# A change to a kernel

A Trainium2 kernel in Tile for eight cores. Each change is traced through the code before it is run; then its result is given, and at the end why.

## The inputs

From the reference program:

~~~python
D_MODEL = 1024
BATCH = 1
SEQ = 512
DEPTH = 1
CHUNK = 64
EPS = 1e-6
A_HEADS = 8
A_DK = 128
A_DV = 256
CONV_W = 4
B_HEADS = 4
B_DK = 256
B_DV = 512
ROPE_BASE = 10000.0
D_FF = 4 * D_MODEL
A_QK = A_HEADS * A_DK
A_V = A_HEADS * A_DV
B_QK = B_HEADS * B_DK
B_V = B_HEADS * B_DV
IN_SIZES = (A_QK, A_QK, A_V, A_V, A_HEADS, A_HEADS, B_QK, B_QK, B_V, B_V, D_MODEL, D_MODEL)
D_IN = sum(IN_SIZES)
kernel_name = "hybrid_gdn_retention_sandwich_block"
_drawn_inputs = setup_float32
def setup_float32(seed: int = 0) -> dict:
    key = jax.random.key(0)
    ks = jax.random.split(key, 16)
    L = DEPTH
    def nrm(k, shape, fan_in):
        return jax.random.normal(k, shape, jnp.float32) * fan_in ** -0.5
    def gain(k, shape):
        return 1.0 + 0.05 * jax.random.normal(k, shape, jnp.float32)
    x = jax.random.normal(ks[0], (BATCH, SEQ, D_MODEL), jnp.float32)
    dt = jnp.exp(jax.random.uniform(ks[8], (L, A_HEADS), jnp.float32,
                                    minval=math.log(1e-3), maxval=math.log(1e-1)))
    dt_bias = dt + jnp.log(-jnp.expm1(-dt))
    a_log = jnp.log(jax.random.uniform(ks[9], (L, A_HEADS), jnp.float32, minval=1.0, maxval=16.0))
    return {
        "x": x,
        "norm_mix_pre": gain(ks[1], (L, D_MODEL)),
        "norm_mix_post": gain(ks[2], (L, D_MODEL)),
        "norm_mlp_pre": gain(ks[3], (L, D_MODEL)),
        "norm_mlp_post": gain(ks[4], (L, D_MODEL)),
        "w_in": nrm(ks[5], (L, D_MODEL, D_IN), D_MODEL),
        "conv_a": nrm(ks[6], (L, CONV_W, 2 * A_QK + A_V), CONV_W),
        "a_log": a_log,
        "dt_bias": dt_bias,
        "norm_a": gain(ks[7], (L, A_DV)),
        "norm_b": gain(ks[10], (L, B_V)),
        "w_br_a": nrm(ks[11], (L, A_V, D_MODEL), A_V),
        "w_br_b": nrm(ks[12], (L, B_V, D_MODEL), B_V),
        "w_out": nrm(ks[13], (L, D_MODEL, D_MODEL), D_MODEL),
        "w_up": nrm(ks[14], (L, D_MODEL, D_FF), D_MODEL),
        "w_down": nrm(ks[15], (L, D_FF, D_MODEL), D_FF),
    }
def setup_float32(seed=0):
    import zlib
    import numpy as np
    out = dict(_drawn_inputs(seed))
    spreads = {}
    factors = {}
    for name, (base, spread) in spreads.items():
        noise = np.random.default_rng([zlib.crc32(name.encode()), seed]).standard_normal(out[name].shape)
        drawn = base * np.exp(spread * noise) if base else spread * noise
        out[name] = __import__('jax').numpy.asarray(drawn.astype(out[name].dtype))
    for name, factor in factors.items():
        out[name] = (out[name] * factor).astype(out[name].dtype)
    return out
def setup_inputs():
    return {k: jnp.asarray(v).astype(jnp.bfloat16) for k, v in setup_float32(0).items()}
~~~

## The kernel

This version passes the check below. Parts that the changes do not touch are left out, as marked.

~~~python
import math
import ml_dtypes
import numpy as np
import concourse.bass as bass
from concourse import mybir
BF = mybir.dt.bfloat16
F32 = mybir.dt.float32
ACT = mybir.ActivationFunctionType
ALU = mybir.AluOpType
GROUP = [list(range(8))]
P = 128
T = 512
D = 1024
KT = 8
EPS = 1e-6
O_QA, O_KA, O_VA, O_ZA, O_BD = 0, 1024, 2048, 4096, 6144
O_QB, O_KB, O_VB, O_GB, O_GA, O_GBB = 6160, 7184, 8208, 10256, 12304, 13328
def input_shard_spec():
    c = ("core_a", "core_b", "hbm")
    return {
# ... lines 21 to 23 left out
        "w_down": (None, c, None),
    }
def _shared_tables():
    idx = np.arange(P)
    eye = np.eye(P, dtype=np.float32)
    incl = (idx[:, None] <= idx[None, :]).astype(np.float32)
    strict = (idx[:, None] > idx[None, :]).astype(np.float32)
    levels = []
    s = 1
    while s < P:
# ... lines 34 to 36 left out
        levels.append((same & up & lo).astype(np.float32))
        s *= 2
    half = np.arange(0, 256, 2, dtype=np.float32)
    inv = np.float32(10000.0) ** (-half / np.float32(256.0))
    ang = inv[:, None] * np.arange(T, dtype=np.float32)[None, :]
    blk = (idx[:, None] % 32 == idx[None, :] % 32).astype(np.float32)
    col = np.arange(32)
    fold = [((idx[:, None] % 16) + 16 * b == col[None, :]).astype(np.float32) for b in range(2)]
# ... lines 45 to 59 stand in the diff
    out = outs[0]
    bf_np = _shared_tables()
    core_np = _core_tables()
# ... lines 63 to 69 stand in the diff
        tc.sbuf_pool(name="act", bufs=1) as ap,
        tc.sbuf_pool(name="tmp", bufs=2) as tp,
        tc.psum_pool(name="pj", bufs=3) as pj,
        tc.psum_pool(name="sm", bufs=5) as sm,
    ):
        def table(name):
            return tc.keep_in_program_order(nc.scalar.preload_act_table_set(name))
        xin = ap.tile([P, 4, D], BF, name="xin", tag="ysa")
        idt = cp.tile([P, P], BF, name="idt")
        vst = cp.tile([52, P], BF, name="vst")
        vrow = lambda nm: ins[nm][0, :].rearrange("(a b) -> a b", b=P)
        nc.scalar.preload_act_table_set("natural_log_exp_and_others")
        for t in range(4):
            nc.sync.dma_start(out=xin[:, t, :], in_=ins["x"][0, t * P : (t + 1) * P, :])
            if t == 1:
                nc.sync.dma_start(out=idt[:], in_=d_bf[:, 0:P])
# ... lines 86 to 93 stand in the diff
        win = ins["w_in"][0].rearrange("(k p) c -> p k c", p=P)
        def load_w(name, off, n):
            t = wp.tile([P, KT, n], BF, name=name, tag=name)
            nc.sync.dma_start(out=t[:], in_=win[:, :, bass.ds(off, n)])
            return t
        w_bd = wp.tile([P, KT, 16], BF, name="w_bd")
        nc.sync.dma_start(out=w_bd[:], in_=win[:, :, O_BD : O_BD + 16])
        w_ka = load_w("w_ka", pid * 128 + O_KA, 128)
        nc.sync.dma_start(out=adt[:, 0, :], in_=ins["a_log"][0:1, :].broadcast_to([P, 8]))
        nc.sync.dma_start(out=adt[:, 1, :], in_=ins["dt_bias"][0:1, :].broadcast_to([P, 8]))
        nc.sync.dma_start(out=vst[48:50, :], in_=vrow("norm_a"))
        nc.sync.dma_start(out=vst[50:52, :], in_=ins["norm_b"][0, bass.ds(pid * 256, 256)].rearrange("(a b) -> a b", b=P))
        nc.sync.dma_start(out=core[:], in_=d_core[bass.ds(pid, 1), :, :].rearrange("o p s -> (o p) s"))
        bf = cp.tile([P, 9 * P], BF, name="bfc")
        nc.sync.dma_start(out=bf[:], in_=d_bf[:, P : 10 * P])
        incl_bf = bf[:, 0:P]
        lvl = [bf[:, (2 + i) * P : (3 + i) * P] for i in range(7)]
        nc.sync.dma_start(out=vst[8:16, :], in_=vrow("norm_mix_post"))
        nc.sync.dma_start(out=vst[16:24, :], in_=vrow("norm_mlp_pre"))
# ... lines 113 to 129 stand in the diff
        wq = cp.tile([P, 256], BF, name="wq")
        for q in range(4):
            nc.sync.dma_start(out=wq[32 * q : 32 * q + 32, :], in_=ins["norm_mlp_post"][0:1, q * 256 : (q + 1) * 256].broadcast_to([32, 256]))
        def load_rows(name, src, tag):
            t = wp.tile([P, 2, D], BF, name=name, tag=tag)
            nc.sync.dma_start(out=t[:], in_=src.rearrange("(k p) c -> p k c", p=P))
            return t
        w_bra = []
        for h in range(2):
            t = wp.tile([P, 1, D], BF, name=f"w_bra{h}", tag=("w_ka", "w_qa")[h])
            nc.sync.dma_start(out=t[:, 0, :], in_=ins["w_br_a"][0, h * P : (h + 1) * P, :])
# ... lines 141 to 155 stand in the diff
        nc.vector.memset(ones_f[:], 1.0)
        mhalf = cp.tile([P, 4], F32, name="mhalf")
        nc.vector.memset(mhalf[:], -0.5)
        id4 = ident.unsqueeze(1).broadcast_to([P, 4, P])
        fc = cp.tile([P, 4 * P], F32, name="fc")
        nc.gpsimd.tensor_copy(fc[:, 0 : 2 * P], bf[:, 0 : 2 * P])
        nc.gpsimd.tensor_copy(fc[:, 2 * P : 3 * P], ident)
# ... lines 163 to 166 left out
        vec = cp.tile([P, 52], F32, name="vec")
        v_mix_pre, v_mix_post, v_mlp_pre, v_mlp_post = (vec[:, 8 * i : 8 * i + 8] for i in range(4))
        c_q, c_k = vec[:, 32:40:2], vec[:, 33:40:2]
        c_v = (vec[:, 40:48:2], vec[:, 41:48:2])
        v_na, v_nb = vec[:, 48:50], vec[:, 50:52]
        def rstd(dst, src, n):
            nc.scalar.activation(dst, src, ACT.Ln, bias=EPS, scale=1.0 / n)
            nc.scalar.activation(dst, dst, ACT.Exp, scale=-0.5)
        xnT = ap.tile([P, KT, T], BF, name="xnT", tag="xn")
        xps = {}
        def evac_x(h):
            c = slice(h * 256, h * 256 + 256)
            for jj in (0, 3, 1, 2):
                src = xps[h, jj]
# ... lines 181 to 200 left out
        MANUAL = {mybir.EngineType.Activation, mybir.EngineType.DVE, mybir.EngineType.PE}
        with tc.manual_schedule(engines=MANUAL):
# ... lines 203 to 212 left out
                    xps[h, jj] = (pj if late else sm).tile([P, 2, 256], F32, name=f"xps{h}{jj}", tag="pj" if late else "sm")
# ... lines 214 to 226 left out
        def g_proj(w, c0, done):
            ps = pj.tile([P, T], F32, name="ps", tag="pj")
            for k in range(KT):
                nc.tensor.matmul(ps[:], w[:, k, c0 : c0 + P], xnT[:, k, :], start=(k == 0), stop=(k == KT - 1))
                if k in (1, 3, 5):
                    yield
            done(ps)
            yield
        clock = [0]
        queue = []
        def defer(n, fn):
            queue.append((clock[0] + n, len(queue), fn))
# ... lines 239 to 245 left out
        def pump(n):
            for _ in range(n):
                flush()
                next(fill, None)
                clock[0] += 1
        def conv_taps(taps, eng):
            dg = tp.tile([P, 4, P], BF, name="cdg")
            for j in range(4):
                eng.tensor_scalar(dg[:, j, :], ident, taps[:, j : j + 1], None, ALU.mult)
            return dg
        def evac_raw(ps):
            raw = tp.tile([P, T + 4], BF, name="rawb")
            nc.vector.memset(raw[:, 0:4], 0.0)
            nc.scalar.copy(raw[:, 4:], ps[:])
            return raw
        def g_conv(raw, dg):
            acc = pj.tile([P, T], F32, name="ps", tag="pj")
            for j in range(4):
                nc.tensor.matmul(acc[:], dg[:, j, :], raw[:, j + 1 : j + 1 + T], start=(j == 0), stop=(j == 3))
                if j == 1:
                    yield
# ... lines 267 to 272 stand in the diff
            sq = tp.tile([P, T], BF, name="sq")
            nc.scalar.activation(sq[:], src2, ACT.Square, scale=0.5)
            return sq
        def l2_sum(sq):
            ps = sm.tile([P, 4], F32, name="l2s", tag="sm")
            for n in range(4):
                nc.tensor.matmul(ps[:, n : n + 1], sq[:, n * P : (n + 1) * P], ones_bf[:, 0:1], start=True, stop=True)
            r = tp.tile([P, 4], F32, name="l2r")
            nc.vector.tensor_scalar(r[:], ps[:], EPS, None, ALU.add)
            r2 = tp.tile([P, 4], F32, name="l2r2")
            nc.gpsimd.tensor_tensor(r2[:], r[:], mhalf[:], ALU.pow)
            return r2
        def l2_diag(r2, scale):
            dg = tp.tile([P, 4, P], BF, name="l2d")
            for n in range(4):
                nc.vector.tensor_scalar(dg[:, n, :], ident, r2[:, n : n + 1], 0.5 * scale, ALU.mult, ALU.mult)
            return dg
        def l2_mul(dst, src2, dg):
            pb = sm.tile([P, T], F32, name="l2b", tag="sm")
            nc.tensor.matmul(pb[:], ones_bf[:], dg[:].rearrange("p a b -> p (a b)"), start=True, stop=True)
            nc.vector.tensor_tensor(dst, src2, pb[:], ALU.mult)
# ... lines 294 to 297 left out
        vT = ap.tile([P, 2, T], BF, name="vT")
# ... lines 299 to 302 left out
        gsB = ap.tile([P, 2, T], BF, name="gsB")
        gsA = ap.tile([P, 2, T], BF, name="gsA")
        gate = ap.tile([P, 8, 2, 2, 32], BF, name="gate", tag="qbT")
        gate_r = ap.tile([P, 8, 2, 2, 32], BF, name="gate_r")
        og = ap.tile([P, 4, 2, P], F32, name="og")
        sqa = ap.tile([P, 4, 2, P], BF, name="sqa")
        ysa = None
        ysb = ap.tile([P, 2, 8, KT, 32], BF, name="ysb", tag="ysb")
        yra = ap.tile([P, 2, 8, KT, 32], BF, name="yra", tag="yra")
        yrb = ap.tile([P, 2, 8, KT, 32], BF, name="yrb", tag="yrb")
# ... lines 313 to 317 left out
        ha = ap.tile([P, 2, 2, 256], BF, name="ha")
        hb = ap.tile([P, 2, T], BF, name="hb")
        hnab = cp.tile([P, 4], F32, name="hnab")
        def collective(stream, dst, src, **kw):
            with tc.collective(replica_groups=GROUP, shared_outs=[dst], sems=1, stream=stream) as cc:
                (recv,) = cc.sems
                inc = cc.remote_dma_broadcast_einops(dst, src, remote_sem=recv, **kw)
                cc.wait_inc(recv, inc, acquire=[dst])
        def filler():
            box = {}
            def gate_silu(dst):
                def fin(ps):
                    e = tp.tile([P, T], F32, name="sil_e")
                    nc.scalar.activation(e[:], ps[:], ACT.Tanh, scale=0.5)
                    def post():
# ... lines 333 to 357 stand in the diff
                    nc.tensor.transpose(vtps[:, n, h * P : (h + 1) * P], vT[:, h, n * P : (n + 1) * P], ident)
            for n in range(4):
# ... lines 360 to 366 stand in the diff
                nc.tensor.matmul(aps[:, n, :], kT[:, n * P : (n + 1) * P], qT[:, n * P : (n + 1) * P], start=True, stop=True)
            nc.vector.tensor_tensor(at[:], aps[:], dT[:], ALU.mult)
# ... lines 369 to 403 stand in the diff
                    nc.tensor.matmul(ps[:], xnT[:, k, t * P : (t + 1) * P], w_vb[:, k, :], start=(k == 0), stop=(k == KT - 1))
                    if k == 3:
# ... lines 406 to 412 stand in the diff
                ps = pj.tile([P, T], F32, name="ps", tag="pj")
                for k in range(2):
                    nc.tensor.matmul(ps[:, 0:n_], kbT[:, k, t * P : (t + 1) * P], qbT[:, k, t * P :], start=(k == 0), stop=(k == 1))
                pt = ap.tile([P, T], BF, name=f"pT{t}", tag=f"pT{t}")
# ... lines 417 to 423 stand in the diff
                for t in range(4):
                    nc.tensor.matmul(ps[:, t * P :], vb[:, t, h * P : (h + 1) * P], pT[t][:, 0 : T - t * P], start=(t == 0), stop=(t == 3), skip_group_check=True)
                sq = tp.tile([P, T], BF, name="sq")
                nc.scalar.activation(sq[:], ps[:], ACT.Square)
# ... lines 428 to 448 stand in the diff
                for jj in range(2):
                    for k in range(2):
                        nc.tensor.matmul(ps[:, jj, :], w[k][:, (j + jj) * P : (j + jj + 1) * P], src[k], start=(k == 0), stop=(k == 1))
                o = ys[:, hf, :, j : j + 2, :].rearrange("p s j t -> p j s t")
                i = ps[:].rearrange("p j (s t) -> p j s t", s=8)
                if j % 4 == 0:
                    nc.vector.tensor_copy(o, i)
                else:
                    nc.scalar.copy(o, i)
                yield
            collective(f"{nm}{hf}", yr[:, hf].rearrange("p r j t -> p r (j t)"), ys[:, hf].rearrange("p s j t -> p s (j t)"), rearrange="R p S f -> S p R f")
        def chain():
            v1ps = sm.tile([P, 52], BF, name="v1ps", tag="sm")
            nc.tensor.transpose(v1ps[:], vst[:], ident[0:52, 0:52])
            kps = pj.tile([P, T], F32, name="ps", tag="pj")
# ... lines 464 to 466 left out
            taps["k"] = conv_taps(c_k, nc.vector)
            hs = ap.tile([P, 4], F32, name="hs")
            tmp8 = ap.tile([P, 2, 8], F32, name="tmp8")
            nc.vector.tensor_tensor(tmp8[:], adt[:], sel.unsqueeze(1).broadcast_to([P, 2, 8]), ALU.mult)
# ... lines 471 to 473 left out
            raw = evac_raw(kps)
# ... lines 475 to 482 left out
            nc.vector.tensor_tensor(
                bdm[:], bd[:].rearrange("p t (a h) -> p t a h", a=2),
                sel.unsqueeze(1).unsqueeze(1).broadcast_to([P, 4, 2, 8]), ALU.mult)
            nc.vector.tensor_reduce(bsel[:], bdm[:], mybir.AxisListType.X, ALU.add)
            zz = ap.tile([P, 4], F32, name="zz")
            nc.vector.tensor_scalar(zz[:], bsel[:, :, 1], hs[:, 1:2], None, ALU.add)
# ... lines 489 to 492 left out
            nc.scalar.activation(th[:], bsel[:, :, 0], ACT.Exp, scale=-1.0)
            nc.scalar.activation(za_[:], za_[:], ACT.Exp, scale=-1.0)
            nc.scalar.activation(za_[:], za_[:], ACT.Ln, bias=1.0)
            yield 1
            c1 = g_conv(raw, taps["k"])
            next(c1)
            beta = ap.tile([P, 4], F32, name="beta")
            nc.vector.tensor_scalar(th[:], th[:], 1.0, None, ALU.add)
            nc.vector.reciprocal(beta[:], th[:])
            nc.vector.tensor_scalar(hbeta[:], beta[:], 0.5, None, ALU.mult)
            dB = ap.tile([P, 4, P], BF, name="dB")
            for n in range(4):
                nc.gpsimd.tensor_scalar(dB[:, n, :], ident, beta[:, n : n + 1], None, ALU.mult)
            try:
# ... lines 507 to 513 stand in the diff
            gS = ap.tile([P, 4, P], F32, name="gS", tag="gS")
            for n in range(4):
                nc.vector.tensor_scalar(gS[:, n, :], strict_f, g[:, n : n + 1], None, ALU.mult)
            yield 2
            silu2(kc[:], acck, ek)
            sqk = l2_sq(kc[:])
            gps = sm.tile([P, 12], F32, name="gps", tag="sm")
# ... lines 521 to 525 left out
            dps = sm.tile([P, 4, P], F32, name="dps", tag="sm")
# ... lines 527 to 533 left out
            nc.vector.tensor_tensor(dT[:], dT[:], incl_bf.unsqueeze(1).broadcast_to([P, 4, P]), ALU.mult)
# ... lines 535 to 570 left out
            X = tp.tile([P, 4, P], BF, name="X")
# ... lines 572 to 578 left out
            for i in range(1, 7):
# ... lines 580 to 587 left out
                if i < 6:
                    xps_ = sm.tile([P, 4, P], F32, name="xps_", tag="sm")
                    mm4(xps_, XT, W)
                    X = tp.tile([P, 4, P], BF, name="X")
# ... lines 592 to 603 left out
            S = None
            for n in range(4):
# ... lines 606 to 608 left out
                if S is not None:
                    nc.tensor.matmul(vn_ps[:], wT[:, n, :], S[:], start=False, stop=True)
                vn = tp.tile([P, 256], BF, name="vn")
# ... lines 612 to 614 left out
                if n < 3:
                    s_ps = sm.tile([P, 256], F32, name="s_ps", tag="sm")
                    nc.tensor.matmul(s_ps[:], kd[:, n, :], vn[:], start=True, stop=True)
                    Sn = tp.tile([P, 256], BF, name="S")
                    if S is None:
                        nc.vector.tensor_copy(Sn[:], s_ps[:])
                    else:
                        nc.vector.scalar_tensor_tensor(Sn[:], S[:], ge[:, 8 + n : 9 + n], s_ps[:], ALU.mult, ALU.add)
                o_ps = sm.tile([P, 2, P], F32, name="o_ps", tag="sm")
                for h in range(2):
                    nc.tensor.matmul(o_ps[:, h, :], vn[:, h * P : (h + 1) * P], at[:, n, :], start=True, stop=(S is None))
                    if S is not None:
                        nc.tensor.matmul(o_ps[:, h, :], S[:, h * P : (h + 1) * P], qe[:, c], start=False, stop=True)
                for h in range(2):
                    nc.vector.scalar_tensor_tensor(og[:, n, h, :], o_ps[:, h, :], hnab[:, h : h + 1], gsA[:, h, c], ALU.mult, ALU.mult)
# ... lines 630 to 654 stand in the diff
                if isinstance(n, str):
                    while n not in done:
# ... lines 657 to 677 stand in the diff
        ln2 = ap.tile([P, 2], F32, name="ln2")
        s22 = ap.tile([P, 2], F32, name="s22")
        def bc(w):
            return w.unsqueeze(2).broadcast_to([P, KT, 32])
        def mid(hf):
            ts = slice(hf * 32, hf * 32 + 32)
            mg = []
            for g_, yr in ((0, yra), (1, yrb)):
                ps = pj.tile([P, KT, 32], F32, name="ps", tag="pj")
                for r in range(8):
                    nc.tensor.matmul(ps[:], ident, yr[:, hf, r, :, :], start=(r == 0), stop=(r == 7))
# ... lines 689 to 697 stand in the diff
                    nc.tensor.matmul(mps[:, j, :], w_out[:, k, j * P : (j + 1) * P], mm[:, k, :], start=(k == 0), stop=(k == KT - 1))
            sq = tp.tile([P, KT, 32], BF, name="nsq", tag="XT")
            nc.scalar.activation(sq[:], mps[:], ACT.Square)
            t1 = tp.tile([P, KT, 32], F32, name="nt1", tag="ra")
            nc.vector.tensor_tensor(t1[:], mps[:], bc(v_mix_post), ALU.mult)
            t2 = tp.tile([P, KT, 32], F32, name="nt2", tag="rb")
            nc.vector.tensor_tensor(t2[:], t1[:], bc(v_mlp_pre), ALU.mult)
            yield
            nps = sm.tile([P, 32], F32, name="nps", tag="sm")
            for j in range(KT):
                nc.tensor.matmul(nps[:], ones_bf[:], sq[:, j, :], start=(j == 0), stop=(j == KT - 1))
            rr = tp.tile([P, 32], F32, name="nr")
            rstd(rr[:], nps[:], D)
            rb = rr[:].unsqueeze(1).broadcast_to([P, KT, 32])
            t3 = tp.tile([P, KT, 32], F32, name="nt3", tag="l2d")
            nc.vector.tensor_tensor(t3[:], t2[:], rb, ALU.mult)
# ... lines 714 to 719 stand in the diff
        def token_major(hf):
            ts = slice(hf * 32, hf * 32 + 32)
            ps = sm.tile([P, 256], F32, name="xtp", tag="sm")
            for j in range(KT):
                q = j // 2
                nc.tensor.matmul(ps[32 * q : 32 * q + 32, (j % 2) * P : (j % 2 + 1) * P], x1[:, j, ts], ident_f, start=True, stop=True)
            nc.vector.tensor_copy(x1t[:, hf, :], ps[:])
# ... lines 727 to 738 stand in the diff
            ff = []
            for f in range(0, 4, 2):
                ps = pj.tile([P, 2, 256], F32, name="ps", tag="pj")
                for i in range(2):
                    for k in range(KT):
                        nc.tensor.matmul(
                            ps[:, i, :].rearrange("p (r t) -> p r t", r=8), w_up[f // 2][:, k, i * P : (i + 1) * P],
                            hr[:, hf, :, k, :], start=(k == 0), stop=(k == KT - 1))
                rl = tp.tile([P, 2, 256], F32, name="rl", tag="sil_e")
                nc.vector.tensor_scalar(rl[:], ps[:], 0.0, None, ALU.max)
                for i in range(2):
                    t = ap.tile([P, 2, P], BF, name=f"ff{hf}{f + i}", tag=f"pT{f + i}" if hf == 0 else f"N{f + i}")
                    nc.scalar.activation(
                        t[:].rearrange("p b (s t) -> p s b t", s=8), rl[:, i, :].rearrange("p (s b t) -> p s b t", s=8, b=2), ACT.Square)
                    ff.append(t)
            yield
            for b in range(2):
                for ch in range(2):
                    ps = pj.tile([P, 512], F32, name="ps", tag="pj")
                    for f in range(4):
# ... lines 759 to 775 stand in the diff
            nc.scalar.activation(sr[:], tot[:], ACT.Ln, bias=EPS, scale=s22[:, hf : hf + 1])
            nc.scalar.activation(sr[:], sr[:], ACT.Exp, bias=ln2[:, hf : hf + 1], scale=-0.5)
            t1 = tp.tile([P, 256], F32, name="ft1", tag="cdg")
# ... lines 779 to 798 stand in the diff
~~~

## The check

Each version is built for the chip and then run in the instruction-level simulator with its race detector on. The run must end, and the outputs must be finite and agree with the reference within bounds. A version can fail by a data race, a semaphore race, a deadlock, NaN or inf, wrong values, a read of memory that it has not written, or a refusal by the build. The simulator fills memory that was never written with NaN and refuses most reads of bytes that still belong to an earlier tile. Tile gives a tile its slot at its first write; tiles of one tag take their slots in the order in which the code first writes them, while other ready work may be reordered; a deadlock over slots is found when the kernel is built. The race detector takes semaphore waits and drains, with what follows from them, as order. Queue order serves between TensorE's matmuls and transposes, except in the row-tile case below; on another engine it does not order a compute instruction's write after an earlier compute instruction's read, whatever the distance. It also counts as data races, when nothing orders them, two engines on one PSUM bank and 32-partition quadrant, reads included; two matmuls from different row tiles of one tiling mode into one bank and quadrant; and two Pool instructions in which different Q7 cores both read or both write the same 16 partitions, the cores being counted from each operand's start partition. A wait on an engine's compute instruction covers its earlier compute instructions. Most reads of SBUF or PSUM bytes last written under another tensor's name are refused, padding included.

## Change 1, to the kernel above

~~~diff
--- before.py
+++ after.py
@@ -45,15 +45,15 @@
     bf = np.concatenate([eye, incl, strict] + levels + [np.cos(ang), np.sin(ang), blk] + fold, axis=1)
     return bf.astype(ml_dtypes.bfloat16)
 def _core_tables():
-    tab = np.zeros((8, P, 8 + T + P), np.float32)
+    tab = np.zeros((8, P, 16 + T), np.float32)
     j = np.arange(P)[:, None]
     i = np.arange(T)[None, :]
     for c in range(8):
         h = c // 2
         lg = math.log1p(-(2.0 ** (-5.0 - h)))
         tab[c, :, c] = 1.0
-        tab[c, :, 8 : 8 + T] = np.exp(lg * np.abs(i - j)) * (i // 64 >= j // 64) / 16.0
-        tab[c, 2 * h : 2 * h + 2, 8 + T :] = 1.0
+        tab[c, :, 16:] = np.exp(lg * np.abs(i - j)) * (i // 64 >= j // 64) / 16.0
+        tab[c, :, 8 + 2 * h : 10 + 2 * h] = 1.0
     return tab
 def kernel(tc, ins, outs):
     nc = tc.nc
@@ -63,7 +63,8 @@
     d_bf = nc.inline_tensor(bf_np, name="tab_bf")
     d_core = nc.inline_tensor(core_np, name="tab_core")
     pid = nc.partition_id()
-    head = nc.snap(pid // 2) if hasattr(nc, "snap") else pid // 2
+    head = nc.snap(pid // 2)
+    qk_off = nc.snap((pid % 2) * 1024 + head * 256 + O_QB)
     with (
         tc.sbuf_pool(name="const", bufs=1) as cp,
         tc.sbuf_pool(name="wts", bufs=1) as wp,
@@ -86,8 +87,8 @@
         nc.sync.dma_start(out=vst[0:8, :], in_=vrow("norm_mix_pre"))
         ident = idt[:]
         adt = cp.tile([P, 2, 8], BF, name="adt")
-        core = cp.tile([P, 8 + T + P], F32, name="core")
-        sel, mask, pairm = core[:, 0:8], core[:, 8 : 8 + T], core[0:8, 8 + T :]
+        core = cp.tile([P, 16 + T], F32, name="core")
+        sel, pairm, mask = core[:, 0:8], core[:, 8:16], core[:, 16:]
         cv = ins["conv_a"][0]
         nc.gpsimd.dma_start(out=vst[32:40, :], in_=cv[:, bass.ds(pid * 128, 1152)].rearrange("t (a b) -> t a b", b=P)[:, 0:9:8, :])
         nc.gpsimd.dma_start(out=vst[40:48, :], in_=cv[:, bass.ds(pid * 256 + 2048, 256)].rearrange("t (a b) -> t a b", b=P))
@@ -113,17 +114,16 @@
         nc.sync.dma_start(out=vst[24:32, :], in_=vrow("norm_mlp_post"))
         w_qa = load_w("w_qa", pid * 128 + O_QA, 128)
         w_va = load_w("w_va", pid * 256 + O_VA, 256)
-        w_gb = load_w("w_gb", pid * 256 + O_GB, 256)
-        w_za = load_w("w_za", pid * 256 + O_ZA, 256)
-        w_ga = load_w("w_ga", pid * 128 + O_GA, 128)
-        w_gg = load_w("w_gg", pid * 128 + O_GBB, 128)
+        w_qk = load_w("w_qk", qk_off, 256)
         rot = cp.tile([P, 2 * T + P + 64], BF, name="rot")
         nc.sync.dma_start(out=rot[:], in_=d_bf[:, 10 * P :])
         fold = [rot[:, 2 * T + P + 32 * b : 2 * T + P + 32 * b + 32] for b in range(2)]
         cos, sin = rot[:, 0:T], rot[:, T : 2 * T]
-        w_kb = load_w("w_kb", head * 256 + O_KB, 256)
-        w_qb = load_w("w_qb", head * 256 + O_QB, 256)
+        w_za = load_w("w_za", pid * 256 + O_ZA, 256)
+        w_gb = load_w("w_gb", pid * 256 + O_GB, 256)
         w_vb = load_w("w_vb", pid * 256 + O_VB, 256)
+        w_ga = load_w("w_ga", pid * 128 + O_GA, 128)
+        w_gg = load_w("w_gg", pid * 128 + O_GBB, 128)
         xown = cp.tile([64, D], BF, name="xown")
         for hf in range(2):
             nc.sync.dma_start(out=xown[hf * 32 : hf * 32 + 32, :], in_=ins["x"][0, bass.ds(pid * 32 + hf * 256, 32), :])
@@ -141,15 +141,12 @@
             w_bra.append(t[:, 0, :])
         w_brb = load_rows("w_brb", ins["w_br_b"][0], "w_va")
         w_brb = [w_brb[:, k, :] for k in range(2)]
-        w_out = wp.tile([P, KT, D], BF, name="w_out", tag="w_out")
-        for h in range(2):
-            nc.sync.dma_start(out=w_out[:, 4 * h : 4 * h + 4, :], in_=ins["w_out"][0, 512 * h : 512 * h + 512, :].rearrange("(k p) c -> p k c", p=P))
         w_up = []
         for h in range(2):
             t = wp.tile([P, KT, 256], BF, name=f"w_up{h}", tag=("w_gb", "w_za")[h])
             nc.sync.dma_start(out=t[:], in_=ins["w_up"][0, :, h * 256 : (h + 1) * 256].rearrange("(k p) c -> p k c", p=P))
             w_up.append(t)
-        w_dn = [load_rows(f"w_dn{h}", ins["w_down"][0, h * 256 : (h + 1) * 256, :], ("w_kb", "w_qb")[h]) for h in range(2)]
+        w_dn = [load_rows(f"w_dn{h}", ins["w_down"][0, h * 256 : (h + 1) * 256, :], ("w_qk", "w_vb")[h]) for h in range(2)]
         ones_bf = cp.tile([P, P], BF, name="ones_bf")
         nc.vector.memset(ones_bf[:], 1.0)
         ones_f = cp.tile([P, P], F32, name="ones_f")
@@ -267,6 +264,16 @@
             e = tp.tile([P, T], F32, name="sil_e")
             nc.scalar.activation(e[:], acc[:], ACT.Tanh, scale=0.5)
             return acc, e
+        def pool_conv(raw, w):
+            acc = tp.tile([P, T], F32, name="vacc")
+            nc.gpsimd.tensor_scalar(acc[:], raw[:, 1 : 1 + T], w[:, 0:1], None, ALU.mult)
+            for j in range(1, 4):
+                nc.gpsimd.scalar_tensor_tensor(acc[:], raw[:, j + 1 : j + 1 + T], w[:, j : j + 1], acc[:], ALU.mult, ALU.add)
+            return acc
+        def tanh_half(acc):
+            e = tp.tile([P, T], F32, name="sil_e")
+            nc.scalar.activation(e[:], acc[:], ACT.Tanh, scale=0.5)
+            return e
         def silu2(dst, acc, e):
             nc.vector.scalar_tensor_tensor(dst, e[:], 1.0, acc[:], ALU.add, ALU.mult)
         def l2_sq(src2):
@@ -333,25 +340,49 @@
                         silu2(dst, ps, e)
                     defer(2, post)
                 return fin
+            def conv_v(h):
+                def fin(ps):
+                    acc = pool_conv(evac_raw(ps), c_v[h])
+                    box[h] = acc
+                return fin
+            def silu_v(h):
+                box[2 + h] = tanh_half(box[h])
+                defer(1, lambda: silu2(vT[:, h, :], box[h], box[2 + h]))
             yield from g_proj(w_qa, 0, lambda ps: box.update(q=evac_raw(ps)))
-            yield from g_proj(w_va, 0, lambda ps: box.update(v0=evac_raw(ps)))
+            yield from g_proj(w_va, 0, conv_v(0))
             acc, e = yield from g_conv(box["q"], taps["q"])
-            taps["v1"] = conv_taps(c_v[1], nc.gpsimd)
             defer(2, lambda: silu2(qc[:], acc, e))
             defer(3, lambda: box.update(sq=l2_sq(qc[:])))
             defer(5, lambda: box.update(r2=l2_sum(box["sq"])))
             defer(8, lambda: box.update(dg=l2_diag(box["r2"], 128.0**-0.5)))
             defer(10, lambda: (l2_mul(qT[:], qc[:], box["dg"]), done.add("qT")))
             yield
-            yield from g_proj(w_va, P, lambda ps: box.update(v1=evac_raw(ps)))
-            acc0, e0 = yield from g_conv(box["v0"], taps["v0"])
-            defer(2, lambda: silu2(vT[:, 0, :], acc0, e0))
-            yield
-            yield from g_proj(w_za, 0, gate_silu(gsA[:, 0, :]))
-            acc1, e1 = yield from g_conv(box["v1"], taps["v1"])
-            defer(2, lambda: silu2(vT[:, 1, :], acc1, e1))
-            yield
-            yield from g_proj(w_za, P, gate_silu(gsA[:, 1, :]))
+            yield from g_proj(w_va, P, conv_v(1))
+            defer(6, lambda: silu_v(0))
+            defer(14, lambda: silu_v(1))
+            rr = [tp.tile([P, T], BF, name=f"r{i}") for i in range(2)]
+            for i in range(2):
+                yield from g_proj(w_qk, i * P, lambda ps, i=i: nc.scalar.copy(rr[i][:], ps[:]))
+            qk = ap.tile([P, 2, T], BF, name="qk")
+            def rotary(i):
+                m0, m1, op = ((cos, sin, ALU.subtract), (sin, cos, ALU.add))[i]
+                a = tp.tile([P, T], BF, name="ra")
+                b = tp.tile([P, T], BF, name="rb")
+                nc.vector.tensor_tensor(a[:], rr[0][:], m0, ALU.mult)
+                nc.vector.tensor_tensor(b[:], rr[1][:], m1, ALU.mult)
+                nc.vector.tensor_tensor(qk[:, i, :], a[:], b[:], op)
+            def gather():
+                collective("qk", qk_r[:].rearrange("p r k t -> p r (k t)"), qk[:].rearrange("p k t -> p (k t)"), repeat="R p f -> S p R f")
+                nc.sync.dma_start(out=kq[:], in_=qk_r[:, bass.ds(head * 2, 2), :, :])
+                w_out.append(wp.tile([P, KT, D], BF, name="w_out", tag="w_out"))
+                for h in range(2):
+                    nc.sync.dma_start(out=w_out[0][:, 4 * h : 4 * h + 4, :], in_=ins["w_out"][0, 512 * h : 512 * h + 512, :].rearrange("(k p) c -> p k c", p=P))
+            defer(1, lambda: rotary(0))
+            defer(3, lambda: rotary(1))
+            defer(4, gather)
+            for h in range(2):
+                yield from g_proj(w_za, h * P, gate_silu(gsA[:, h, :]))
+            yield from g_proj(w_gb, 0, gate_silu(gsB[:, 0, :]))
             vtps = sm.tile([P, 4, 256], BF, name="vtps", tag="sm")
             for n in range(4):
                 for h in range(2):
@@ -360,7 +391,6 @@
                 nc.scalar.activation(vbe[:, n, :], vtps[:, n, :], ACT.Copy, scale=hbeta[:, n : n + 1])
             done.add("vbe")
             yield
-            yield from g_proj(w_gb, 0, gate_silu(gsB[:, 0, :]))
             assert "qT" in done and "kT" in done
             aps = sm.tile([P, 4, P], F32, name="aps", tag="sm")
             for n in range(4):
@@ -369,35 +399,6 @@
             defer(1, lambda: (nc.vector.tensor_tensor(qe[:], qT[:], eT[:], ALU.mult), done.add("at")))
             yield
             yield from g_proj(w_gb, P, gate_silu(gsB[:, 1, :]))
-            def gate_done(i):
-                def fin(ps):
-                    e = tp.tile([P, T], F32, name="sil_e")
-                    nc.scalar.activation(e[:], ps[:], ACT.Tanh, scale=0.5)
-                    defer(2, lambda: nc.vector.tensor_scalar(
-                        gate[:, :, i, :, :], e[:].rearrange("p (h s t) -> p s h t", h=2, s=8), 0.5, 0.5, ALU.mult, ALU.add))
-                return fin
-            yield from g_proj(w_ga, 0, gate_done(0))
-            yield from g_proj(w_gg, 0, gate_done(1))
-            table("natural_log_exp_and_others")
-            done.add("gates")
-            defer(2, lambda: collective("g", gate_r[:].rearrange("p r g h t -> p r (g h t)"), gate[:].rearrange("p s g h t -> p s (g h t)"), rearrange="R p S f -> S p R f"))
-            def rotary_post(r, o, i):
-                m0, m1, op = ((cos, sin, ALU.subtract), (sin, cos, ALU.add))[i]
-                a = tp.tile([P, T], BF, name="ra")
-                b = tp.tile([P, T], BF, name="rb")
-                nc.vector.tensor_tensor(a[:], r[0][:], m0, ALU.mult)
-                nc.vector.tensor_tensor(b[:], r[1][:], m1, ALU.mult)
-                nc.vector.tensor_tensor(o[:, i, :], a[:], b[:], op)
-            def g_rotary(w, nm):
-                r = [tp.tile([P, T], BF, name=f"r{i}") for i in range(2)]
-                for i in range(2):
-                    yield from g_proj(w, i * P, lambda ps, i=i: nc.scalar.copy(r[i][:], ps[:]))
-                o = ap.tile([P, 2, T], BF, name=nm, tag=nm)
-                defer(1, lambda: rotary_post(r, o, 0))
-                defer(3, lambda: rotary_post(r, o, 1))
-                box[nm] = o
-            yield from g_rotary(w_kb, "kbT")
-            yield from g_rotary(w_qb, "qbR")
             for t in range(4):
                 ps = pj.tile([P, 256], F32, name="psv", tag="pj")
                 for k in range(KT):
@@ -406,7 +407,7 @@
                         yield
                 nc.scalar.copy(vb[:, t, :], ps[:])
                 yield
-            kbT, qbT = box["kbT"], box["qbR"]
+            qbT, kbT = kq[:, 0], kq[:, 1]
             pT = []
             for t in range(4):
                 n_ = T - t * P
@@ -417,7 +418,6 @@
                 nc.vector.tensor_tensor(pt[:, 0:n_], ps[:, 0:n_], mask[:, 0:n_], ALU.mult)
                 pT.append(pt)
                 yield
-            ssb = sm.tile([1, T], F32, name="ssb", tag="sm")
             sqs = []
             for h in range(2):
                 ps = pj.tile([P, T], F32, name="ps", tag="pj")
@@ -428,21 +428,64 @@
                 sqs.append(sq)
                 nc.vector.scalar_tensor_tensor(hb[:, h, :], ps[:], hnab[:, 2 + h : 3 + h], gsB[:, h, :], ALU.mult, ALU.mult)
                 yield
-            for h in range(2):
-                nc.tensor.matmul(ssb[:], ones_bf[:, 0:1], sqs[h][:], start=(h == 0), stop=(h == 1))
-            ssb_s = ap.tile([1, T], F32, name="ssb_s")
+            ssb = sm.tile([P, 4], F32, name="ssb", tag="sm")
+            for n in range(4):
+                for h in range(2):
+                    nc.tensor.matmul(ssb[:, n : n + 1], sqs[h][:, n * P : (n + 1) * P], ones_bf[:, 0:1], start=(h == 0), stop=(h == 1))
+            ssb_s = ap.tile([P, 4], F32, name="ssb_s")
             nc.vector.tensor_copy(ssb_s[:], ssb[:])
-            ssb_r = ap.tile([8, T], F32, name="ssb_r")
-            collective("s", ssb_r[:], ssb_s[:], repeat="R p f -> S (R p) f")
-            yield
-            done.add("ssb")
+            ssb_r = ap.tile([P, 8, 4], F32, name="ssb_r")
+            collective("s", ssb_r[:], ssb_s[:], repeat="R p f -> S p R f")
+            def rb_sum():
+                m = ap.tile([P, 4, 8], F32, name="ssb_m")
+                nc.vector.tensor_tensor(m[:], ssb_r[:].rearrange("p r n -> p n r"), pairm.unsqueeze(1).broadcast_to([P, 4, 8]), ALU.mult)
+                sb = ap.tile([P, 4], F32, name="ssb_p")
+                nc.vector.tensor_reduce(sb[:], m[:], mybir.AxisListType.X, ALU.add)
+                box["rb"] = pow_rstd(sb[:], 512.0, 4)
+            def rb_mul():
+                pb = row_bcast(box["rb"], 4)
+                for h in range(2):
+                    nc.vector.tensor_tensor(hb[:, h, :], hb[:, h, :], pb[:], ALU.mult)
+                done.add("hb")
+            defer(5, rb_sum)
+            defer(8, rb_mul)
+            yield
+            def gate_done(i):
+                def fin(ps):
+                    e = tanh_half(ps)
+                    defer(2, lambda: nc.vector.tensor_scalar(
+                        gate[:, :, i, :, :], e[:].rearrange("p (h s t) -> p s h t", h=2, s=8), 0.5, 0.5, ALU.mult, ALU.add))
+                return fin
+            yield from g_proj(w_ga, 0, gate_done(0))
             xo_ps = sm.tile([P, KT, 64], F32, name="xo_ps", tag="sm")
             for j in range(KT):
                 nc.tensor.matmul(xo_ps[:, j, :], xown[:, j * P : (j + 1) * P], ident[0:64, 0:64], start=True, stop=True)
             nc.vector.tensor_copy(xo[:], xo_ps[:])
             nc.gpsimd.tensor_tensor(xw[:], xo[:], v_mlp_pre.unsqueeze(2).broadcast_to([P, KT, 64]), ALU.mult)
             yield
-            chain_out["ssb_r"] = ssb_r
+            yield from g_proj(w_gg, 0, gate_done(1))
+            table("natural_log_exp_and_others")
+            defer(2, lambda: collective("g", gate_r[:].rearrange("p r g h t -> p r (g h t)"), gate[:].rearrange("p s g h t -> p s (g h t)"), rearrange="R p S f -> S p R f"))
+            while "hb" not in done:
+                yield
+            for hf in range(2):
+                yield from g_branch_out(w_brb, [hb[:, k, hf * 256 : hf * 256 + 256] for k in range(2)], "b", hf, ysb, yrb)
+            done.add("end")
+            while True:
+                yield
+        def pow_rstd(src, n, width):
+            v = tp.tile([P, 4], F32, name="pw")
+            nc.vector.tensor_scalar(v[:, 0:width], src, 1.0 / n, EPS, ALU.mult, ALU.add)
+            w = tp.tile([P, 4], F32, name="pw2")
+            nc.gpsimd.tensor_tensor(w[:, 0:width], v[:, 0:width], mhalf[:, 0:width], ALU.pow)
+            return w
+        def row_bcast(w, width):
+            dg = tp.tile([P, 4, P], BF, name="l2d")
+            for n in range(width):
+                nc.vector.tensor_scalar(dg[:, n, :], ident, w[:, n : n + 1], None, ALU.mult)
+            pb = sm.tile([P, T], F32, name="l2b", tag="sm")
+            nc.tensor.matmul(pb[:, 0 : width * P], ones_bf[:], dg[:, 0:width, :], start=True, stop=True)
+            return pb
         def g_branch_out(w, src, nm, hf, ys, yr):
             for j in range(0, KT, 2):
                 ps = pj.tile([P, 2, 256], F32, name="ps", tag="pj")
@@ -507,7 +550,6 @@
                 next(c1)
             except StopIteration as stop_:
                 acck, ek = stop_.value
-            taps["v0"] = conv_taps(c_v[0], nc.gpsimd)
             g = ap.tile([P, 4], F32, name="g")
             nc.vector.scalar_tensor_tensor(g[:], zz[:], 0.0, za_[:], ALU.max, ALU.add)
             nc.vector.tensor_scalar(g[:], g[:], hs[:, 2:3], -1.0, ALU.mult, ALU.mult)
@@ -630,25 +672,37 @@
                 nc.scalar.activation(sqa[:, n], o_ps[:], ACT.Square)
                 S = Sn
                 yield 2
-            yield "gates"
-            yield 1
-            for hf in range(2):
-                n = 2 * hf + 1
-                ssa = sm.tile([P, 256], F32, name="ssa", tag="sm")
-                for m in range(2):
-                    for h in range(2):
-                        nc.tensor.matmul(ssa[:, m * P : (m + 1) * P], ones_bf[:], sqa[:, n - 1 + m, h, :], start=(h == 0), stop=(h == 1))
-                rA = tp.tile([P, 2, P], F32, name="rA")
-                rstd(rA[:].rearrange("p m t -> p (m t)"), ssa[:], 256.0)
-                yield 1
-                nc.vector.tensor_tensor(
-                    ha[:, hf].rearrange("p h (m t) -> p m h t", m=2), og[:, n - 1 : n + 1],
-                    rA[:].unsqueeze(2).broadcast_to([P, 2, 2, P]), ALU.mult)
-            yield "ssb"
+                if n % 2 == 1:
+                    hf = n // 2
+                    ssa = sm.tile([P, 2], F32, name="ssa", tag="sm")
+                    for m in range(2):
+                        for h in range(2):
+                            nc.tensor.matmul(ssa[:, m : m + 1], sqa[:, n - 1 + m, h, :], ones_bf[:, 0:1], start=(h == 0), stop=(h == 1))
+                    box[hf] = pow_rstd(ssa[:], 256.0, 2)
+                    if hf == 0:
+                        defer(3, lambda: a_out(0))
+            yield 3
+            a_out(1)
+        def a_out(hf):
+            n = 2 * hf
+            pb = row_bcast(box[hf], 2)
+            nc.vector.tensor_tensor(
+                ha[:, hf].rearrange("p h (m t) -> p m h t", m=2), og[:, n : n + 2],
+                pb[:, 0:256].rearrange("p (m t) -> p m t", m=2).unsqueeze(2).broadcast_to([P, 2, 2, P]), ALU.mult)
+            gen = g_branch_out(w_bra, [ha[:, hf, k, :] for k in range(2)], "a", hf, ysa, yra)
+            def step():
+                if next(gen, 0) != 0:
+                    defer(1, step)
+                else:
+                    done.add(f"a{hf}")
+            defer(2, step)
         ysa = ap.tile([P, 2, 8, KT, 32], BF, name="ysa", tag="ysa")
+        qk_r = wp.tile([P, 8, 2, T], BF, name="qk_r", tag="w_out")
+        kq = ap.tile([P, 2, 2, T], BF, name="kq")
+        w_out = []
+        box = {}
         done = set()
         taps = {}
-        chain_out = {}
         fill = filler()
         with tc.manual_schedule(engines=MANUAL):
             for n in chain():
@@ -657,21 +711,9 @@
                         pump(1)
                 else:
                     pump(n)
-            while queue:
+            while not {"a0", "a1", "end"} <= done:
                 pump(1)
-            pump(1)
-            for hf in range(2):
-                for _ in g_branch_out(w_bra, [ha[:, hf, k, :] for k in range(2)], "a", hf, ysa, yra):
-                    pass
-            rps = pj.tile([P, T], F32, name="ps", tag="pj")
-            nc.tensor.matmul(rps[:], pairm, chain_out["ssb_r"][:], start=True, stop=True)
-            rB = ap.tile([P, T], F32, name="rB", tag="rB")
-            rstd(rB[:], rps[:], 512.0)
-            for h in range(2):
-                nc.vector.tensor_tensor(hb[:, h, :], hb[:, h, :], rB[:], ALU.mult)
-            for hf in range(2):
-                for _ in g_branch_out(w_brb, [hb[:, k, hf * 256 : hf * 256 + 256] for k in range(2)], "b", hf, ysb, yrb):
-                    pass
+            w_out = w_out[0]
         x1 = ap.tile([P, KT, 64], F32, name="x1", tag="dTb")
         x1t = ap.tile([P, 2, 256], F32, name="x1t", tag="eT")
         hr = ap.tile([P, 2, 8, KT, 32], BF, name="hr", tag="xn")
@@ -689,9 +731,11 @@
                 m = tp.tile([P, KT, 32], F32, name=f"mg{g_}", tag=f"r{g_}")
                 nc.vector.tensor_tensor(m[:], ps[:], gate_r[:, :, g_, hf, :], ALU.mult)
                 mg.append(m)
-                yield
+                if g_ == 0:
+                    yield
             mm = tp.tile([P, KT, 32], BF, name="mm", tag="X")
             nc.vector.tensor_tensor(mm[:], mg[0][:], mg[1][:], ALU.add)
+            yield
             mps = sm.tile([P, KT, 32], F32, name="mps", tag="sm")
             for j in range(KT):
                 for k in range(KT):
@@ -714,6 +758,7 @@
             hx = tp.tile([P, KT, 32], BF, name="hx", tag="W")
             nc.vector.tensor_tensor(hx[:], t3[:], xw[:, :, ts], ALU.add)
             collective(f"h{hf}", hr[:, hf].rearrange("p r j t -> p r (j t)"), hx[:].rearrange("p j t -> p (j t)"), repeat="R p f -> S p R f")
+            yield
             nc.vector.tensor_tensor(t1[:], t1[:], rb, ALU.mult)
             nc.vector.tensor_tensor(x1[:, :, ts], t1[:], xo[:, :, ts], ALU.add)
             yield
@@ -727,12 +772,14 @@
             s1 = tp.tile([P, 1], F32, name="s1")
             junk = tp.tile([P, 256], BF, name="junk2", tag="vn")
             nc.scalar.activation(junk[:], ps[:], ACT.Square, accum_out=s1[:])
+            yield
             tot = sm.tile([P, 1], F32, name="tot", tag="sm")
             nc.tensor.matmul(tot[:], blk_f, s1[:], start=True, stop=True)
             nc.scalar.activation(ln2[:, hf : hf + 1], tot[:], ACT.Ln, bias=EPS, scale=1.0 / D)
             nc.scalar.activation(s22[:, hf : hf + 1], ln2[:, hf : hf + 1], ACT.Exp, scale=-2.0)
             nc.vector.tensor_scalar(s22[:, hf : hf + 1], s22[:, hf : hf + 1], 1.0 / D, None, ALU.mult)
             nc.vector.tensor_scalar(ln2[:, hf : hf + 1], ln2[:, hf : hf + 1], -1.0, None, ALU.mult)
+            yield
         ysf = ap.tile([P, 2, 2, D], BF, name="ysf", tag="ysb")
         yrf = ap.tile([P, 2, 2, D], BF, name="yrf", tag="yrb")
         def mlp(hf):
@@ -759,17 +806,19 @@
                         nc.tensor.matmul(ps[:], ff[f][:, b, :], w_dn[f // 2][:, f % 2, ch * 512 : ch * 512 + 512], start=(f == 0), stop=(f == 3))
                     o = ysf[:, hf, b, ch * 512 : ch * 512 + 512]
                     (nc.vector.tensor_copy if ch == 0 else nc.scalar.copy)(o, ps[:])
-            collective(f"f{hf}", yrf[:, hf].rearrange("p b c -> p (b c)"), ysf[:, hf].rearrange("p b c -> p (b c)"), rearrange="R (S t) f -> S (R t) f")
-            yield
+                    if ch == 1:
+                        collective(f"f{hf}{b}", yrf[:, hf, b], ysf[:, hf, b], rearrange="R (S t) f -> S (R t) f")
+                    yield
         or_ = wp.tile([P, 2, 8, 256], BF, name="or_", tag="w_out")
         def final(hf):
             ps = sm.tile([P, 256], F32, name="fps", tag="sm")
-            for q in range(4):
-                for b in range(2):
+            for b in range(2):
+                for q in range(4):
                     nc.tensor.matmul(ps[32 * q : 32 * q + 32, :], fold[b], yrf[:, hf, b, q * 256 : q * 256 + 256], start=(b == 0), stop=(b == 1))
             s1 = tp.tile([P, 1], F32, name="s1")
             junk = tp.tile([P, 256], BF, name="junk2", tag="vn")
             nc.scalar.activation(junk[:], ps[:], ACT.Square, accum_out=s1[:])
+            yield
             tot = sm.tile([P, 1], F32, name="tot", tag="sm")
             nc.tensor.matmul(tot[:], blk_f, s1[:], start=True, stop=True)
             sr = tp.tile([P, 1], F32, name="sr")
@@ -779,20 +828,16 @@
             nc.vector.scalar_tensor_tensor(t1[:], ps[:], sr[:], wq[:], ALU.mult, ALU.mult)
             os_ = tp.tile([P, 256], BF, name="os_", tag="S")
             nc.vector.tensor_tensor(os_[:], t1[:], x1t[:, hf, :], ALU.add)
-            collective(f"o{hf}", or_[:, hf], os_[:], repeat="R p f -> S p R f")
-            for q in range(4):
-                (nc.sync if q % 2 == 0 else nc.scalar).dma_start(
-                    out=out[0, hf * 256 : hf * 256 + 256, q * 256 : q * 256 + 256].rearrange("(r t) f -> t r f", t=32),
-                    in_=or_[32 * q : 32 * q + 32, hf])
-        with tc.manual_schedule(engines={mybir.EngineType.Activation, mybir.EngineType.DVE, mybir.EngineType.PE}):
+            for u in range(2):
+                collective(f"o{hf}{u}", or_[64 * u : 64 * u + 64, hf], os_[64 * u : 64 * u + 64, :], repeat="R p f -> S p R f")
+                for q in range(2 * u, 2 * u + 2):
+                    (nc.sync if q % 2 == 0 else nc.scalar).dma_start(
+                        out=out[0, hf * 256 : hf * 256 + 256, q * 256 : q * 256 + 256].rearrange("(r t) f -> t r f", t=32),
+                        in_=or_[32 * q : 32 * q + 32, hf])
+            yield
+        with tc.manual_schedule(engines=MANUAL):
             m, p = [mid(0), mid(1)], [mlp(0), mlp(1)]
-            for i in (0, 1, 0, 0, 1, 0, 1, 1):
-                next(m[i])
-            next(p[0])
-            token_major(0)
-            next(p[0])
-            next(p[1])
-            token_major(1)
-            final(0)
-            next(p[1])
-            final(1)
+            tk, fn = [token_major(0), token_major(1)], [final(0), final(1)]
+            for g_ in (m[0], m[1], m[0], m[0], m[1], m[0], m[1], m[0], m[1], p[0], m[1], tk[0], p[0], tk[0], p[0], p[0], p[0],
+                       p[1], tk[1], p[1], tk[1], fn[0], p[1], fn[0], p[1], p[1], fn[1], fn[1]):
+                next(g_)
~~~

### Trace

1. The hunks in order.
   - Tables: `core` shrinks to [P, 16+T], with `pairm` at 8:16 and `mask` at 16:.
   - Offsets: `head` and `qk_off` come from `nc.snap`.
   - Weights: `w_qk` replaces `w_kb` and `w_qb`; the `w_out` load moves; `w_dn` takes tags `w_qk` and `w_vb`.
   - New helpers: `pool_conv`, `tanh_half`, `conv_v`, `silu_v`, `rotary`, `gather` (tile `qk_r` in tag `w_out`, tile `kq`).
   - Filler: scores read `kq`; the gates move later; `ssb` becomes [P,4]; `rb_sum`, `rb_mul`, `pow_rstd`, `row_bcast` are added.
   - Chain: `ssa` becomes [P,2]; `a_out` steps through the defer queue.
   - Tail: new yields in `mid`, `token_major`, `mlp`, `final`; `f` and `o` collectives split in two.

2. Core table. The host writes `tab[c, :, 8 + 2 * h : 10 + 2 * h] = 1.0`, so core 5 (h=2) marks columns 12 and 13, which is `pairm` entries 4 and 5, the ranks of that head. The mask spans 16..527, width 512, equal to T. One DMA fills all 528 columns. Consistent.

3. Which core projects what? `qk_off` = (pid%2)·1024 + head·256 + 6160. Core 0 gets 6160 (q, head 0), core 1 gets 7184 = O_KB (k, head 0), core 7 gets 7184+768 = 7952, ending at 8208 = O_VB. `kq` reads ranks head·2 and head·2+1, so `kq[:, 0]` is q and `kq[:, 1]` is k, matching `qbT, kbT = kq[:, 0], kq[:, 1]`.

4. Deferred work, with C the pump that starts `w_qk`. Each `g_proj` takes four pumps. `r0` is copied at C+3 and `r1` at C+7. At C+8 the defers land on C+9 (rotary 0), C+11 (rotary 1) and C+12 (gather), so `qk` is whole before the collective. `silu_v(0)` runs at C+6 and its `silu2` at C+7; `silu_v(1)` at C+14 and C+15. The gates of za0, za1 and gb0 end at C+11, C+15 and C+19, so `vtps` transposes `vT` at C+20. Both halves exist by then. `box[1]` was set at C-1.

5. Does the two-slot `sil_e` tag deadlock? Writes and last reads in order: v0 (6,7), gsA0 (11,13), v1 (14,15 in flush), gsA1 (15 after that flush, 17), gsB0 (19,21). Never more than two are live. The three `pj` slots: gsA0's PSUM tile lives C+8..C+13, gsA1's from C+12, gsB0's from C+16; at most two. `rawb` keeps its former order: k, q, v0, v1.

6. `pool_conv`. Operands are `raw` (SBUF bf16), `w[:, j:j+1]` (SBUF `vec`) and `acc` (SBUF fp32); none is in PSUM, as the Trainium skill on PSUM requires of GpSimd. All start at partition 0, so each core stays on its own 16 partitions; the in-place chain is ordered by Tile. Taps j read columns j+1..j+512 as the matmul convolution did, and `raw` has 516 columns, 0:4 zeroed.

7. Slot sharing of `qk_r`, `w_out`, `or_`. `qk_r` is 8·2·512·2 = 16384 bytes, `w_out` 8·1024·2 = 16384. First writes follow code order: collective, then the `w_out` DMAs inside `gather`, then `or_`. The `w_out` DMA must wait for the `kq` DMA's read, and `kq` waits for `wait_inc(..., acquire=[dst])`, by which all peers have landed. Could SP stall in a cycle? `w_dn1` may sit ahead of `kq` in SP's queue and waits for the `w_vb` projections; on PE those precede the score matmuls and do not need `kq`. No cycle.

8. B norm. `ssb[:, n]` takes h=0 with start, h=1 with stop, closing before the next column opens, so a later start clears only a finished group's bits. `rb_sum` multiplies [P,4,8] by `pairm` and reduces to [P,4]; divisor 512 = two cores of 256. `rb_mul` comes three pumps later and adds "hb"; the branch generator waits for it. `row_bcast` gives `pb[., n*128+i] = w[i, n]`. All operand shapes hold 512 elements. Its `dg[:, 0:width, :]` is three-dimensional against a flat output of equal count; whether the builder minds is not shown. The element order is identical.

9. A norm. At n=1 and n=3, `ssa[:, m]` uses `sqa[:, n-1+m]`, already squared. `a_out(0)` comes three pumps later; the next `pow_rstd` is six pumps off, so two `pw2` slots suffice with `rb` beside them. `step`: four yields give None (not 0), the fifth `next` emits the collective and returns 0, then `a{hf}` is added. The inner `box` of `filler` and the outer one are separate dicts, so keys 0 and 1 do not collide. `flush` is left out; deferring from inside it rests on those lines.

10. Gates. gg finishes at X, its post runs at X+2, the collective at X+3 (deferred from X+1). The eight branch pumps guarantee it is flushed before "end". `gate_r` is then complete for `mid`.

11. Tail counts. `mid` has five yields; m[0] sits at positions 0,2,3,5,7 and m[1] at 1,4,6,8,10. `h0` is emitted at 5, `h1` at 8, and p[0] starts at 9. `mlp` has five yields and each p appears five times; `tk` and `fn` have two each and appear twice. No StopIteration. fn[0] comes after all of p[0], so `f00` and `f01` exist. x1 half 1 is done at position 10, before tk[1].

12. `final` now runs b outside q: the four q groups are open together in one bank. They write partitions 32q..32q+31, one quadrant each. Per the Trainium skill on PSUM, the zero region is bank × quadrants written, so q=1's start does not clear q=0's bits. `fold[b]` spans all 128 rows, so these are column tiles, not row tiles; the same page allows those in one bank. The split `o` collective sends os_ rows 0:64 and 64:128, and each q's DMA reads inside its own half.

13. Space. Removed: `w_kb`/`w_qb` 8 KiB, `kbT`/`qbR` 4, `rA` 2 (two slots), `rB` 2, old `ssb` pair 4. Added: `w_qk` 4, `kq` 4, `qk` 2, `vacc` 4. A net shrink.

14. Weighing. No access was found unordered, unwritten or miscounted. The riskiest new access is `w_out` overwriting `qk_r`; the line `nc.sync.dma_start(out=kq[:], ...)` ahead of the `w_out` loads, after the acquiring collective, closes it. Residual doubt lies with the builder's view of the 3-D moving operand, `nc.snap` without its guard, and the interleaved `fold` groups. The forecast is a pass.

Verdict before the run: it passes the check (chance of passing: 74 in 100).

### Result

The version was refused by the build.

~~~text
ValueError: I-598: Engine Pool is invalid for TensorScalarPtr instruction. Must be DVE. A scalar_tensor_tensor runs only on the Vector engine (DVE), and the compiler refuses the program. Use nc.vector.scalar_tensor_tensor
~~~

## Trying a fix

The message says that a TensorScalarPtr instruction was built for engine Pool in the form `scalar_tensor_tensor`, which only the Vector engine runs. The change adds one such call on Pool, in `pool_conv`: `nc.gpsimd.scalar_tensor_tensor(acc[:], raw[:, j + 1 : j + 1 + T], w[:, j : j + 1], acc[:], ALU.mult, ALU.add)`, for j = 1, 2, 3. Every other printed `scalar_tensor_tensor` is on `nc.vector`. Memory placement and partitions are not the issue; the opcode is. To stay on Pool, the repair must multiply by the tap and add with instructions Pool has. The passing kernel used both kinds: `nc.gpsimd.tensor_scalar` with a per-partition scalar for `dB`, and `nc.gpsimd.tensor_tensor` for `xw`. Splitting the call keeps the convolution on Pool, as the change intended, and leaves the hand-written Vector order alone.

~~~diff
--- before.py
+++ after.py
@@ -269,5 +269,7 @@
             nc.gpsimd.tensor_scalar(acc[:], raw[:, 1 : 1 + T], w[:, 0:1], None, ALU.mult)
             for j in range(1, 4):
-                nc.gpsimd.scalar_tensor_tensor(acc[:], raw[:, j + 1 : j + 1 + T], w[:, j : j + 1], acc[:], ALU.mult, ALU.add)
+                vm = tp.tile([P, T], F32, name="vmul")
+                nc.gpsimd.tensor_scalar(vm[:], raw[:, j + 1 : j + 1 + T], w[:, j : j + 1], None, ALU.mult)
+                nc.gpsimd.tensor_tensor(acc[:], acc[:], vm[:], ALU.add)
             return acc
         def tanh_half(acc):
~~~

Both replacement forms already built on Pool, and all operands start at partition 0, so each core keeps its own 16 partitions. The new tag `vmul` holds two fp32 slots, 4 KiB per partition; the change freed about 6 KiB net, so it should fit. Values stay fp32. The main risk is a second fault behind this refusal, such as the three-dimensional moving operand in `row_bcast` or the runtime-indexed read into `kq`. A pass is somewhat more likely than not. Chance of passing: 62 in 100.

The patched version passed the check.

The run confirms that the refusal came from the fused Pool call and that no second fault stood behind it; it was a simulator run, not a chip. The patch cures the fault for the check and undoes nothing of the change: the v convolution stays on Pool. It gives up 4 KiB per partition for `vmul` and runs seven Pool instructions per half instead of four. The printed code shows no other place to mend.

## Why change 1 failed

The deciding rule comes from the build's message: a `scalar_tensor_tensor` belongs to the Vector engine alone, whatever its ALU operations and the shapes, memories or partitions of its operands. Before the change two things kept these lines clear of it: `silu2` and the update of `Sn` issued the instruction on `nc.vector`, and the v convolution ran as TensorE matmuls in `g_conv`.

On a chip. The build refuses this version, so no program exists and nothing reaches a chip.

The trace in hindsight. Step 6 stood on the faulty line and let it through. It checked that the operands of `pool_conv` are in SBUF, that all start at partition 0 and that the columns match, and it took the instruction itself to be available on Pool. Whether the engine has the instruction was never asked. The step does not even name `scalar_tensor_tensor`.

The printed code held a warning, though not a proof. In its printed lines before the change, `nc.gpsimd` issues `tensor_copy`, `tensor_tensor`, `tensor_scalar` and DMAs, and no `scalar_tensor_tensor`.

Step 14 forecast a pass, which was wrong, and placed the residual doubt on `row_bcast`'s three-dimensional operand, `nc.snap` and the `fold` groups. All three stand unchanged in the patched version, which passed. The list in step 1 named `pool_conv` as a new helper without its instructions or their engine.

To carry over. When a change moves arithmetic onto GpSimd, check each instruction by name and not only its operands: a `scalar_tensor_tensor` is refused there, while a `tensor_scalar` multiply followed by a `tensor_tensor` add builds.
